# A change to a kernel

A Trainium2 kernel in raw Bass. Each change is traced through the code before it is run; then its result is given, and at the end why.

## The inputs

From the reference program:

~~~python
D_MODEL = 1024
BATCH = 1
SEQ = 256
DEPTH = 1
HEAD_DIM = 64
SB_HEADS = 4
DSA_HEADS = 4
NSA_HEADS = 4
BRANCH_WIDTH = 4 * HEAD_DIM
IDX_HEADS = 4
IDX_DIM = 64
DSA_TOPK = 256
CMP_LEN = 32
CMP_STRIDE = 16
CMP_HIDDEN = 128
SEL_LEN = 64
SEL_TOPN = 16
WINDOW = 512
N_MEM = 256
MEM_HEADS = 4
MEM_HEAD_DIM = 64
D_FF = ((8 * D_MODEL + 3 * 256 - 1) // (3 * 256)) * 256
Q_BLOCK = 128
ROPE_THETA = 10000.0
RMS_EPS = 1e-6
FORCED_SCORE = 1e4
IN_SPLITS = (
    ('q_a', SB_HEADS * HEAD_DIM), ('k_a', SB_HEADS * HEAD_DIM), ('v_a', SB_HEADS * HEAD_DIM),
    ('q_b', DSA_HEADS * HEAD_DIM), ('k_b', HEAD_DIM), ('v_b', HEAD_DIM),
    ('q_idx', IDX_HEADS * IDX_DIM), ('k_idx', IDX_DIM), ('w_idx', IDX_HEADS),
    ('q_c', NSA_HEADS * HEAD_DIM), ('k_cmp', HEAD_DIM), ('v_cmp', HEAD_DIM),
    ('k_sel', HEAD_DIM), ('v_sel', HEAD_DIM), ('k_win', HEAD_DIM), ('v_win', HEAD_DIM),
    ('g_c', NSA_HEADS * 3),
    ('g_merge', 3 * D_MODEL),
)
FOX_HEADS = 8
def setup_inputs(seed=0):
    out = dict(first_inputs(seed))
    for name, value in second_inputs(seed + 1).items():
        if name != "x":
            out[name + "_2"] = value
    return out
def setup_inputs(seed=0):
    import zlib
    import numpy as np
    out = dict(_drawn_inputs(seed))
    spreads = {}
    factors = {'cmp_pos_k': 8.0,
     'cmp_pos_v': 3.814,
     'norm_mem_q': 8.0,
     'norm_mem_kv': 6.516,
     'q_norm_gain_2': 8.0,
     'k_norm_gain_2': 8.0,
     'fox_out_gain_2': 8.0,
     'ret_out_gain_2': 8.0}
    for name, (base, spread) in spreads.items():
        noise = np.random.default_rng([zlib.crc32(name.encode()), seed]).standard_normal(out[name].shape)
        drawn = base * np.exp(spread * noise) if base else spread * noise
        out[name] = __import__('jax').numpy.asarray(drawn.astype(out[name].dtype))
    for name, factor in factors.items():
        out[name] = (out[name] * factor).astype(out[name].dtype)
    return out
~~~

## The kernel

This version passes the check below. Parts that the changes do not touch are left out, as marked.

~~~python
from contextlib import ExitStack
import numpy as np
import concourse.bass as bass
from concourse import mybir
F32 = mybir.dt.float32
F32R = mybir.dt.float32r
ALU = mybir.AluOpType
ACT = mybir.ActivationFunctionType
X = mybir.AxisListType.X
P = 128
T = 256
NT = T // P
# ... lines 13 to 73 left out
def plan():
# ... lines 75 to 82 left out
    for i in range(2, 16):
        blocks += [("mlp_in", i), ("mlp_out", i - 2)]
    blocks += [("mlp_out", 14), ("mlp_out", 15)]
# ... lines 86 to 105 left out
    def block(*b, evac_now=True, ahead=True, hidden_first=False, between=None):
# ... lines 107 to 120 left out
        if evac_now and b[0] not in ("up", "out", "mem_o", "ffn_out", "out2", "mlp_out"):
# ... lines 122 to 290 left out
    for i in range(1, 11):
# ... lines 292 to 302 left out
        if i == 8:
            add("ada_bias", 0, 12)
            add("mod", 0)
# ... lines 306 to 313 left out
    after = {0: [], 1: [("rope2", 0)], 2: [("diag", 4)], 3: [("rstd_row", 4), ("rope2", 1)],
             4: [("turn_ret", 0), ("turn_ret", 1)],
             5: [("turn_ret", 2), ("turn_ret", 3), ("forget",), ("final_norm",)],
             6: [("log_f",), ("fox_square", 0)], 7: [("forget_sum",), ("fox_norm", 0)],
             8: [("fox_square", 1), ("ret_scores", 0), ("ret_scores", 1)],
             9: [("fox_norm", 1)],
# ... lines 320 to 333 left out
    steps([("turn_p", 20), ("turn_p", 21), ("scores", 22), ("scores", 23), ("mix_scale", 0, 1), ("mix_tanh", 0),
           ("mix_gate", 0, 0), ("ada_bias", 12, 20), ("mod", 1)])
# ... lines 336 to 355 left out
    rounds(where["mlp_out", 0])
    add("rstd_row", 6)
    split(where["mlp_out", 0])
# ... lines 359 to 361 left out
    for i in range(2, 16):
# ... lines 363 to 370 left out
        rounds(where["mlp_out", i - 1])
        if i > 2:
            evac(where["mlp_in", i])
        block("mlp_out", i - 2)
# ... lines 375 to 381 left out
    block("mlp_out", 14)
    block("mlp_out", 15)
# ... lines 384 to 422 left out
def weight_stream(w):
# ... lines 424 to 434 left out
    of = dict(
# ... lines 436 to 443 left out
        mlp_out=lambda j: whole_rows(w["w_mlp_out_2"][0], j), ada=ada,
# ... lines 445 to 451 left out
def two_blocks_kernel(nc, d, stream, consts_dram, out_dram):
    parts, blocks, where, raw_order = plan()
    table = [step for part in parts.values() for step in part]
    with ExitStack() as ctx:
        names = {}
        def sb(stack, name, shape, dt=F32):
            return stack.enter_context(nc.sbuf_tensor("sb_" + name, shape, dt))
        def sem(name):
            if name not in names:
                names[name] = ctx.enter_context(nc.semaphore(name))
            return names[name]
# ... lines 463 to 470 left out
        mod = sb(ctx, "mod", [P, 48])
# ... lines 472 to 528 left out
        banks = [ctx.enter_context(nc.psum_tensor(f"bank{b}", [P, 512], F32)) for b in range(8)]
# ... lines 530 to 559 left out
        def shaped(flat, what, s=None):
            kind = what[0]
            if kind in ("up", "out", "ffn_out", "out2", "mlp_out", "mem_o"):
# ... lines 563 to 579 left out
        lease, uses, fills = {}, [0] * 8, [0] * 8
        turn_of = {"stream": 0, "score": 0, "turn": 0}
        POOL = {"stream": (0, 1), "score": (4, 5), "turn": (6, 7)}
        def wait_filled(eng, key):
            b, n, _ = lease[key]
            eng.wait_ge(filled[b], n)
            return banks[b]
        def free(ins, key):
            return ins.then_inc(freed[lease[key][0]], 1)
        def wait_evacuated(eng, key):
            b, _, n = lease[key]
            eng.wait_ge(freed[b], n)
# ... lines 592 to 621 left out
        def _(pe):
            def claim(key, bank):
# ... lines 624 to 629 left out
                lease[key] = (bank, fills[bank] + 1, uses[bank])
                stay_warm(banks[bank], IDLE.get(key, 0))
                return banks[bank]
            def stay_warm(ps, n):
                for _ in range(n):
                    nc.tensor.matmul(ps[:, 0:P], ones[:, :], ones[:, :], start=True, stop=True)
            def fill(ins, key):
                b = lease[key][0]
                fills[b] += 1
                ins.then_inc(filled[b], 1)
            pe.wait_ge(sem("ones_set"), 1)
            def product(out, terms):
                n = len(terms)
                for i, (a_hi, a_lo, b_hi, b_lo) in enumerate(terms):
                    nc.tensor.matmul(out, a_hi, b_hi, start=(i == 0), stop=False)
                    nc.tensor.matmul(out, a_hi, b_lo, start=False, stop=False)
                    last = nc.tensor.matmul(out, a_lo, b_hi, start=False, stop=(i == n - 1))
                return last
            def step(outs, k, pairs, opens=(0,)):
                for i, (out, (a_hi, a_lo), (b_hi, b_lo)) in enumerate(zip(outs, *pairs)):
                    nc.tensor.matmul(out, a_hi, b_hi, start=(k == 0 and i in opens), stop=False,
                                     skip_group_check=True)
                    nc.tensor.matmul(out, a_hi, b_lo, start=False, stop=False, skip_group_check=True)
                    last = nc.tensor.matmul(out, a_lo, b_hi, start=False, stop=(k == KD - 1), skip_group_check=True)
                return last
            def weights(s):
                if s >= 2:
                    pe.wait_ge(sem("lo_ready"), s)
                w = blocks[s]
                return shaped(place(hi, s), w, s), shaped(place(lo, s), w, s)
            def half(n, cut):
                return range(n) if cut is None else range(n // 2 * cut, n // 2 * (cut + 1))
            def by_token(s, key, bank, x_hi, x_lo, n, ready=None, cut=None):
                ps = banks[lease[key][0]] if cut else claim(key, bank)
                w_hi, w_lo = weights(s)
                if ready is not None:
                    for k in half(KD, cut):
                        ready(k)
                        last = step([ps[:, t * n:t * n + n] for t in range(NT)], k, (
                            [(x_hi[:, k, t * P:t * P + P], x_lo[:, k, t * P:t * P + P]) for t in range(NT)],
                            [(w_hi[:, k, :], w_lo[:, k, :])] * NT))
                    return last
                for t in half(NT, cut):
                    tok = slice(t * P, t * P + P)
                    last = product(ps[:, t * n:t * n + n], [
                        (x_hi[:, k, tok], x_lo[:, k, tok], w_hi[:, k, :], w_lo[:, k, :]) for k in range(KD)])
                return last
            def by_feature(s, key, bank, x_hi, x_lo, ready=None, cut=None, wide=0):
                ps = banks[lease[key][0]] if cut else claim(key, bank)
                w_hi, w_lo = weights(s)
                if ready is not None:
                    for k in half(KD, cut):
                        ready(k)
                        last = step([ps[:, m * T:m * T + T] for m in range(2)], k, (
                            [(w_hi[:, k, m * P:m * P + P], w_lo[:, k, m * P:m * P + P]) for m in range(2)],
                            [(x_hi[:, k, :], x_lo[:, k, :])] * 2))
                    return last
                if wide:
                    f = slice(0, P)
                    rows = [x[:, :, :].rearrange("p k t -> p (k t)") for x in (x_hi, x_lo)]
                    for k in range(KD):
                        n = T + 2 if k < wide else T
                        step([ps[:, 0:n]], k, ([(w_hi[:, k, f], w_lo[:, k, f])], [[x[:, k * T:k * T + n] for x in rows]]))
                for m in range(1, 2) if wide else half(2, cut):
                    f = slice(m * P, m * P + P)
                    last = product(ps[:, m * T:m * T + T], [
                        (w_hi[:, k, f], w_lo[:, k, f], x_hi[:, k, :], x_lo[:, k, :]) for k in range(KD)])
                return last
            def accumulate(s, cut, group, x_hi, x_lo, k0, first, last_one):
                w_hi, w_lo = weights(s)
                def bank_of(c):
                    return OUT2_BANK[c] if group == "out2" else c
                for c in half(4, cut):
                    key = (group, c)
                    ps = claim(key, bank_of(c)) if first and key not in lease else banks[bank_of(c)]
                    for m in range(2):
                        f = slice((2 * c + m) * P, (2 * c + m + 1) * P)
                        out = ps[:, m * T:m * T + T]
                        for k in range(2):
                            x1, x2 = x_hi[:, k0 + k, :], x_lo[:, k0 + k, :]
                            nc.tensor.matmul(out, w_hi[:, k, f], x1, start=(first and k == m == 0), stop=False,
                                             skip_group_check=True)
                            nc.tensor.matmul(out, w_hi[:, k, f], x2, start=False, stop=False, skip_group_check=True)
                            last = nc.tensor.matmul(out, w_lo[:, k, f], x1, start=False, stop=last_one and k == 1,
                                                    skip_group_check=True)
                    if last_one and c < 3:
                        fill(last, key)
                return last, (group, 3)
            def take(s, cut=None):
                kind, j = blocks[s][0], blocks[s][-1]
                key = ("block", s)
                if kind == "proj2" and PROJ2_BLOCKS[j][0] == FF:
                    ps = claim(key, "stream")
                    w_hi, w_lo = weights(s)
                    last = product(ps[0:FH, 0:T], [
                        (w_hi[:, k, :], w_lo[:, k, :], u_hi[:, k, :], u_lo[:, k, :]) for k in range(KD)])
                elif kind == "proj" and j == 8:
                    ps = claim(key, "stream")
                    w_hi, w_lo = weights(s)
                    last = product(ps[0:TAIL, 0:T], [
                        (w_hi[:, k, :], w_lo[:, k, :], u_hi[:, k, :], u_lo[:, k, :]) for k in range(KD)])
                elif kind in ("proj", "proj2"):
                    n = 0 if kind == "proj" else 5
                    bank = j if kind == "proj" and j < 4 else j + 1 if kind == "proj2" and j < 3 else "stream"
                    ready = half_of_first if s == 1 else split_of(n) if j == (kind == "proj2") else None
                    if kind == "proj" and j < 2:
                        last = by_feature(s, key, bank, u_hi, u_lo, ready)
                    else:
                        last = by_token(s, key, bank, u_hi, u_lo, width(s), ready, cut)
                elif kind == "gate":
                    last = by_feature(s, key, "stream", u_hi, u_lo, None, cut)
                elif kind == "mem_k":
                    last = by_feature(s, key, "score", mem_t_hi, mem_t_lo, split_of(1))
                elif kind == "mem_q":
                    last = by_feature(s, key, 1, u_hi, u_lo, split_of(2), cut)
                elif kind == "ffn_in":
                    last = by_feature(s, key, j if j < 2 else "score", u_hi, u_lo, split_of(3) if j == 0 else None, cut, 7 if j in (2, 4, 7) else 0)
                elif kind == "mlp_in":
                    return mlp_in(s, j, cut)
                elif kind == "up":
                    return up(s, j, cut)
                else:
                    if kind == "out":
                        if j == 0:
                            claim((kind, 0), 0)
                        pe.wait_ge(sem("merged_split"), j + 1)
                        args = (merged_hi, merged_lo, 2 * j, j == 0, j == 3)
                    elif kind == "out2":
                        wait_evacuated(pe, ("turn_mixed", j))
                        part = mixed[:, int(j < 2)]
                        args = (part[:, 0], part[:, 1], 2 * (j % 2), j == 2, j == 1)
                    elif kind == "mem_o":
                        claim((kind, 0), 0)
                        for t in range(NT):
                            wait_evacuated(pe, ("turn_mem", t))
                        args = (mem_t_hi, mem_t_lo, 0, True, True)
                    else:
                        n = 11 if kind == "ffn_out" else 16
                        pe.wait_ge(sem("hidden_ready"), 2 * j + 2 if kind == "ffn_out" else 22 + j + 1)
                        args = (hid_hi, hid_lo, 2 * (j % 2), j == 0, j == n - 1)
                    last, key = accumulate(s, cut, kind, *args)
                    if not args[4] and cut != 0:
                        used_at[s] = ("block_used", sum(x[0] == "block_used" for x in used_at.values()) + 1)
                        last.then_inc(sem("block_used"), 1)
                        return
                if cut == 0:
                    return
                fill(last, key)
                used_at[s] = (key,)
                used_at[PROJ2_0] = (("shift", 5),)
            def mlp_in(s, j, cut):
                if j >= RAW_MLP:
                    if j == RAW_MLP:
                        pe.wait_ge(sem("u6_lo"), KD)
                    key = ("block", s)
                    last = by_feature(s, key, MLP_BANK[3 * (j % 2)][0], u_hi, u_lo, None, cut,
                                      7 if j in (6, 9) else 0)
                    if cut != 0:
                        fill(last, key)
                        used_at[s] = (key,)
                    return
                w_hi, w_lo = weights(s)
                keys = [("mlp", j, m) for m in range(2)]
                if j == 0:
                    outs = [claim(keys[m], MLP_BANK[0][m]) for m in range(2)]
                    pe.wait_ge(sem("shift_lo"), KD + 1)
                    for k in range(KD):
                        pe.wait_ge(sem("raw6_lo"), k + 1)
# ... lines 798 to 812 left out
            def mem_v(i):
# ... lines 814 to 817 left out
                ps = banks[0]
# ... lines 819 to 874 left out
            def ssq_cols(n, c=None):
                ps = banks[lease["ssq_cols", n][0]] if c else claim(("ssq_cols", n), "turn")
# ... lines 877 to 939 left out
            def pv_stick(hd):
# ... lines 941 to 945 left out
                o0 = banks[O_BANK[0]][:, HD * hd:HD * hd + HD]
                o1 = banks[O_BANK[0]][:, HD * (4 + hd):HD * (4 + hd) + HD]
# ... lines 948 to 973 left out
            def cmp_product(i, part):
                key = ("cmp_hidden", i)
                w = shaped(raw_ready(pe, ("cmp_w1", i)), ("cmp_w1", i))
                ps = banks[lease[key][0]] if part else claim(key, "turn")
# ... lines 978 to 1054 left out
            def pv(u):
# ... lines 1056 to 1058 left out
                if ("o", g) not in lease:
# ... lines 1060 to 1065 left out
                for m in range(2):
                    at = HD * {"b": 4 * t + 2 * i + m, "c": 2 * i + m, "mem": 4 * t + 2 * i + m, "fox": 2 * i + m}[kind]
                    for kt in range(keys):
# ... lines 1069 to 1074 left out
                        last = nc.tensor.matmul(banks[O_BANK[g]][:, at:at + HD], p, v,
# ... lines 1076 to 1135 left out
            def ret_pv(hd):
# ... lines 1137 to 1142 left out
                o0, o1 = (banks[O_BANK[8 + t]][:, RD * hd:RD * hd + RD] for t in range(NT))
# ... lines 1144 to 1163 left out
        def _(act):
# ... lines 1165 to 1253 left out
            def shift(i):
                act.wait_ge(sem("mod_ready"), i + 1)
                if i:
                    nc.scalar.copy(wide_hi[:, :, T:T + 2], mod[:, 24:32].unsqueeze(2).broadcast_to([P, KD, 2])) \
                        .then_inc(sem("shift_hi"), 1)
                for k in range(0 if i else KD):
                    nc.scalar.activation(shift_hi[:, k, :], ones[:, :], ACT.Copy, scale=mod[:, k:k + 1]) \
# ... lines 1261 to 1264 left out
            def u_norm(n, k):
                act.wait_ge(sem(f"u{n}_scaled"), k + 1)
                at = 24 * (n - 5) + k
                nc.scalar.activation(u_hi[:, k, :], scaled[:, k % 4, :], ACT.Identity, bias=mod[:, at:at + 1]) \
# ... lines 1269 to 1422 left out
        def _(dve):
# ... lines 1424 to 1428 left out
            tt, ts, stt = nc.vector.tensor_tensor, nc.vector.tensor_scalar, nc.vector.scalar_tensor_tensor
# ... lines 1430 to 1489 left out
            def hidden(s):
# ... lines 1491 to 1499 left out
                elif kind == "mlp_in":
# ... lines 1501 to 1509 left out
                    if j >= 2:
                        wait_used(dve, where["mlp_out", j - 2])
# ... lines 1512 to 1523 left out
            def u_split(n, c):
# ... lines 1525 to 1527 left out
                for k in (2 * c, 2 * c + 1):
                    dve.wait_ge(sem(part + "_hi"), k + 1)
                    up, dst = u_of(n)
                    stt(dst[:, k, :], source_of(n)[:, k, :], gain_col(n, k), f32(up[:, k, :]), ALU.mult,
                        ALU.subtract).then_inc(sem(part + "_lo"), 1)
            def shift(i):
                if i:
                    dve.wait_ge(sem("shift_hi"), KD + 1)
                    tt(wide_lo[:, :, T:T + 2], mod[:, 24:32].unsqueeze(2).broadcast_to([P, KD, 2]),
                       f32(wide_hi[:, :, T:T + 2]), ALU.subtract).then_inc(sem("shift_lo"), 1)
                for k in range(0 if i else KD):
                    dve.wait_ge(sem("shift_hi"), k + 1)
                    stt(shift_lo[:, k, :], ones[:, :], mod[:, k:k + 1], f32(shift_hi[:, k, :]), ALU.mult,
                        ALU.subtract).then_inc(sem("shift_lo"), 1)
            def evac_raw(n):
# ... lines 1543 to 1546 left out
                for t in range(NT):
                    last = stt(proj2[:, t, c:c + 256], ps[:, t * T:t * T + T], rstd[:, 5, t:t + 1],
# ... lines 1549 to 1558 left out
            def rstd_of(n):
                key = ("ssq_cols", n)
                ps = wait_filled(dve, key)
                if n == 5:
                    s = ps[:, 0:2 * NT].rearrange("p (t w) -> p w t", w=2)
                    link(ts(mean_square[:, 4, :], s[:, 0, :], 1.0 / D, EPS, ALU.mult, ALU.add))
                    ins = stt(mean_square[:, 5, :], mean_square[:, 4, :], EPS, s[:, 1, :], ALU.mult, ALU.add)
# ... lines 1566 to 1574 left out
            def u_norm(n, k):
# ... lines 1576 to 1584 left out
                stt(u_lo[:, k, :], scaled[:, k % 4, :], mod[:, at:at + 1], f32(u_hi[:, k, :]), ALU.add,
                    ALU.subtract).then_inc(sem(f"u{n}_lo"), 1)
            def u_scale(n, k):
# ... lines 1588 to 1594 left out
                stt(scaled[:, k % 4, :], h[:, k, :], root, rstd_bc[:, ROW_SLOT[n], :], ALU.mult, ALU.mult) \
                    .then_inc(sem(f"u{n}_scaled"), 1)
            turned = [0]
            def wait_turn_hi(key):
                turned[0] += 1
                dve.wait_ge(sem("turn_hi"), turned[0])
                return banks[lease[key][0]]
# ... lines 1602 to 1616 left out
            def weigh_cols():
                gain = cols[:, COL_AT["norm_final"]:COL_AT["norm_final"] + KD]
                nc.vector.memset(weigh[:, :, 0], 1.0)
                link(stt(weigh[:, :, 1], gain, 1.0 / D, gain, ALU.mult, ALU.mult))
# ... lines 1621 to 1644 left out
            def stick(hd):
# ... lines 1646 to 1652 left out
                free(stt(z, ps[:, 0:3 * P], SCALE, cst("strict"), ALU.mult, ALU.add), ("stick", hd))
                wait_evacuated(dve, ("stick", hd))
                nc.vector.engine_nop().then_inc(sem("stick_masked"), 1)
                for i in range(2 if b else 0):
                    dve.wait_ge(sem("log_ready"), hd + i)
                    stt(prob_t[:, i, 0:3 * P], masked[:, i, 0:3 * P], 0.0, prob[:, i, 0:3 * P], ALU.max, ALU.add) \
                        .then_inc(sem("softplus_ready"), 1)
            def suffix(hd):
# ... lines 1661 to 1663 left out
                stt(z, ps[:, 0:3 * P], -1.0, z, ALU.mult, ALU.add).then_inc(sem("stick_summed"), 1)
# ... lines 1665 to 1715 left out
            def cmp_hid():
# ... lines 1717 to 1720 left out
                link(stt(hid_t[:, :, 0:NC], hid_t[:, :, 0:NC], 1.0, hid_x[:, :, 0:NC], ALU.add, ALU.mult))
# ... lines 1722 to 1724 left out
            def cmp_scores():
# ... lines 1726 to 1728 left out
                for t in range(NT):
                    mask = cst("cmpneg")[:, t * NC:t * NC + NC].unsqueeze(1).broadcast_to([P, 4, NC])
                    last = stt(cmp_s[:, t, :, :], src[:, t, :, 0:NC], SCALE, mask, ALU.mult, ALU.add)
# ... lines 1732 to 1754 left out
            def scores(u):
# ... lines 1756 to 1772 left out
                free(stt(dst, src, 1.0 if kind == "fox" else SCALE, mask.unsqueeze(1).broadcast_to([P, 2, n]),
# ... lines 1774 to 1792 left out
                    dve.wait_ge(sem("exp_done"), EXP_ORDER[u] + 1)
                    free(nc.vector.engine_nop(), ("scores", u))
            def o_mem_(t):
                dve.wait_ge(sem("pv_done"), 18 + 2 * t)
                r = rden[:, 12:16, :].rearrange("p u s -> p (u s)")
                if t == 0:
                    for u in (14, 15):
                        free(nc.vector.engine_nop(), ("scores", u))
                    inverse_den(12, 4)
                key = ("o", GROUP["mem"](t))
                free(o_tile(o_mem[:, t, :], banks[lease[key][0]], r, t), key)
            def o_group(g):
                key = ("o", g)
                if g == 1:
                    ps = wait_filled(dve, key)
                    for t in range(NT):
                        last = tt(o_rows[:, t, 512:768].rearrange("p (h c) -> p h c", h=4),
                                  ps[:, t * 256:t * 256 + 256].rearrange("p (h c) -> p h c", h=4),
                                  over(cmp_d[:, 4 * t:4 * t + 4], HD), ALU.mult)
                    free(last, key)
                    return
                done = {0: 4, 3: 8, 4: 12, 2: 16, 8: 24, 6: 28, 7: 32}[g]
                dve.wait_ge(sem("pv_done"), done)
                if g in (0, 2, 8):
                    ps = banks[O_BANK[g]]
                if g == 0:
                    free(ts(o_rows[:, :, 0:256], ps[:, :].rearrange("p (t c) -> p t c", t=NT), 0.5, None, ALU.mult),
                         key)
                elif g in (3, 4):
                    t = g - 3
                    r = inverse_den(4 + 4 * t, 4)
                    link(tt(rden[:, 4 + 4 * t:8 + 4 * t, :], rden[:, 4 + 4 * t:8 + 4 * t, :],
                            gate_c[:, t, :, 1:3], ALU.mult))
                    x = spare.rearrange("p (m c) -> p m c", c=HD)
                    free(tt(x, banks[O_BANK[g]][:, :].rearrange("p (m c) -> p m c", c=HD), over(r, HD), ALU.mult),
                         key)
                    wait_evacuated(dve, key)
                    x = spare.rearrange("p (h s c) -> p h s c", h=4, s=2)
                    dst = o_rows[:, t, 512:768].rearrange("p (h c) -> p h c", h=4)
                    link(tt(dst, dst, x[:, :, 0, :], ALU.add))
                    tt(dst, dst, x[:, :, 1, :], ALU.add).then_inc(sem("branch_c_done"), 1)
                    dve.wait_ge(sem("branch_c_done"), t + 1)
                elif g == 2:
                    r = inverse_den(0, 4)
                    link(ts(r, r, 0.5, None, ALU.mult))
                    for t in range(NT):
                        last = o_tile(o_rows[:, t, 256:512], ps, r, t)
                    free(last, key)
                elif g in (6, 7):
                    t = g - 6
                    if t == 0:
                        for c in range(8):
                            wait_evacuated(dve, ("turn_fox", c))
                    r = inverse_den(16 + 4 * t, 4)
                    free(tt(fox_out[:, t, 0:512].rearrange("p (m c) -> p m c", c=HD),
                            banks[O_BANK[g]][:, :].rearrange("p (m c) -> p m c", c=HD), over(r, HD), ALU.mult), key)
                else:
                    for t in range(NT):
                        free(nc.vector.tensor_copy(ret_rows[t], banks[O_BANK[8 + t]][:, :]), ("o", 8 + t))
            def merge(i, c):
                j = UP_ORDER[i]
                key = ("up", j, c)
                ps = wait_filled(dve, key)
                g = gates[:, 8 * j + 2 * c:8 * j + 2 * c + 2, :].rearrange("p m n -> p (m n)")
                dst = merged[:, c, :]
                x = (dst, part_of(c), part_of(c + 4))[i]
                if i == 2 and c >= 2:
                    dve.wait_ge(sem("branch_merged"), c - 1)
                dve.wait_ge(sem("gate_ready"), 4 * j + c + 1)
                free(stt(x, g, 1.0, ps[:, :], ALU.add, ALU.mult), key)
            def merge_sum(c):
                wait_evacuated(dve, ("up", UP_ORDER[2], c))
                dve.wait_ge(sem("branch_merged"), c + 1)
                dst = merged[:, c, :]
                tt(dst, dst, part_of(c + 4), ALU.add).then_inc(sem("all_merged"), 1)
            def merged_lo_(c):
                dve.wait_ge(sem("merged_hi_ready"), c + 1)
                two = slice(2 * c, 2 * c + 2)
                tt(merged_lo[:, two, :].rearrange("p m n -> p (m n)"), merged[:, c, :],
                   f32(merged_hi[:, two, :].rearrange("p m n -> p (m n)")), ALU.subtract) \
                    .then_inc(sem("merged_split"), 1)
            def residual(i, c):
                key = (("out", "mem_o", "ffn_out", "out2", "mlp_out")[i], c)
                ps = wait_filled(dve, key)
                if i == 0 and c == 0:
                    for n in range(2):
                        dve.wait_ge(sem(f"x{n}_loaded"), 16)
                x, two = ps[:, :].rearrange("p (m n) -> p m n", m=2), slice(2 * c, 2 * c + 2)
                if i < 3:
                    free(tt(h[:, two, :], h[:, two, :], x, ALU.add), key)
                    return
                for m in range(2):
# ... lines 1885 to 1890 stand in the diff
                for k in range(KD):
                    at = COL_AT["norm_final"] + k
                    last = stt(h[:, k, :], h[:, k, :], cols[:, at:at + 1], rstd_bc[:, ROW_SLOT[4], :],
                               ALU.mult, ALU.mult)
                link(last)
            def ada(j):
                x = shaped(raw_ready(dve, ("ada", j)), ("ada", j))
                if j == 0:
                    dve.wait_ge(sem("c_ready"), 1)
                for m in range(2):
                    ins = stt(x[:, m, :], x[:, m, :], 1.0, c_row[:, :], ALU.mult, ALU.mult,
                              accum_out=mod[:, 2 * j + m:2 * j + m + 1])
                ins.then_inc(sem("ada_ready"), 1)
            def ada_bias(j0, j1):
                dve.wait_ge(sem("ada_ready"), j1)
                c = COL_AT["b_ada"]
                some = slice(2 * j0, 2 * j1)
                link(tt(mod[:, some], mod[:, some], cols[:, c + 2 * j0:c + 2 * j1], ALU.add))
            def modulation(i):
                new = mod[:, 24 * i + 8:24 * i + 16]
                if i == 0:
                    gain = cols[:, COL_AT["norm_final"]:COL_AT["norm_final"] + KD]
                    ins = stt(scale1[:, i, :], new, 1.0, gain, ALU.add, ALU.mult)
                else:
                    ins = ts(scale1[:, i, :], new, 1.0, None, ALU.add)
                ins.then_inc(sem("mod_ready"), 1)
                dve.wait_ge(sem("mod_ready"), i + 1)
            def squares(x, scratch, dst, n, last=True):
                link(tt(scratch, x, x, ALU.mult))
                link(nc.vector.tensor_reduce(dst, scratch.rearrange("p (h c) -> p h c", c=n), X, ALU.add))
                ins = ts(dst, dst, n * EPS, None, ALU.add)
                if last:
                    ins.then_inc(sem("head_squares"), 1)
            def fox_square(s):
                c = (FQ, FK)[s]
                wait_evacuated(dve, ("block", where["proj2", PROJ2_LAST[c]]))
                for t in range(NT):
                    squares(proj2[:, t, c:c + 512], masked[:, t, :], fstat[:, s, FH * t:FH * t + FH], HD, t == 1)
                dve.wait_ge(sem("head_squares"), s + 1)
            def fox_norm(s):
                dve.wait_ge(sem("head_rstd"), s + 1)
                dve.wait_ge(sem("gains_loaded"), 16 * 5)
                root = HD ** 0.5
                if s == 0:
                    ts(gain_q, gain_q, SCALE * root, None, ALU.mult)
                    link(ts(gain_k, gain_k, root, None, ALU.mult))
                gain = (gain_q, gain_k)[s].unsqueeze(1).broadcast_to([P, FH, HD])
                for t in range(NT):
                    x = proj2[:, t, (FQ, FK)[s]:(FQ, FK)[s] + 512].rearrange("p (h c) -> p h c", c=HD)
                    dst = aug[:, t, s, :, 0:HD]
                    link(tt(dst, x, over(fstat[:, s, FH * t:FH * t + FH], HD), ALU.mult))
                    last = tt(dst, dst, gain, ALU.mult)
                last.then_inc(sem("aug_ready"), 1)
            def forget():
                key = ("forget",)
                ps = wait_filled(dve, key)
                dve.wait_ge(sem("gains_loaded"), 16 * 5)
                free(tt(logit[:, :, :], ps[:, 0:NT * FH].rearrange("p (t h) -> p t h", t=NT),
                        b_forget.unsqueeze(1).broadcast_to([P, NT, FH]), ALU.add), key)
                wait_evacuated(dve, key)
            def log_f():
                dve.wait_ge(sem("soft_ready"), 1)
                stt(soft[:, :, :], logit[:, :, :], 0.0, soft[:, :, :], ALU.min, ALU.subtract) \
                    .then_inc(sem("log_f_ready"), 1)
                nc.vector.memset(aug[:, :, 0, :, HD], 1.0)
                nc.vector.memset(aug[:, :, 1, :, HD + 1], 1.0)
            def forget_sum():
                key = ("forget_sum",)
                ps = wait_filled(dve, key)
                x = ps[:, 0:NT * FH].rearrange("p (t h) -> p t h", t=NT)
                nc.vector.tensor_copy(aug[:, :, 0, :, HD + 1], x)
                free(ts(aug[:, :, 1, :, HD], x, -1.0, None, ALU.mult), key)
                wait_evacuated(dve, key)
                nc.vector.engine_nop().then_inc(sem("aug_ready"), 1)
            def rope2(s):
                wait_evacuated(dve, ("block", where["proj2", PROJ2_LAST[(RQ, RK)[s]]]))
                for t in range(NT):
                    x = proj2[:, t, (RQ, RK)[s]:(RQ, RK)[s] + 512].rearrange("p (h a c) -> p h a c", h=RH, a=2)
                    a, b = (masked[:, i, :].rearrange("p (h a c) -> p h a c", h=RH, a=2) for i in range(2))
                    cs, sn, ns = (cst(w)[:, 64 * t:64 * t + 64] for w in ("cos2", "sin2", "nsin2"))
# ... lines 1971 to 1989 left out
                else:
                    wait_evacuated(dve, ("o", 6 + t))
                    squares(fox_rows[t], proj2[:, t, FK:FK + 512], fstat[:, 3 + t, 0:FH], HD)
            def mix_scale(part, t):
                i = 3 + t if part else 2
                n = HD if part else RD
                dve.wait_ge(sem("head_rstd"), i + 1)
                x = fox_rows[t] if part else ret_rows[t]
                r = fstat[:, i, 0:FH] if part else fstat[:, i, RH * t:RH * t + RH]
                heads_x = x.rearrange("p (h c) -> p h c", c=n)
                link(tt(heads_x, heads_x, over(r, n), ALU.mult))
                gain = out_gain[:, 0:512] if part else out_gain[:, 512:1024]
                link(stt(x, x, 0.5 * float(np.sqrt(n)), gain, ALU.mult, ALU.mult))
            def mix_gate(part, t):
                dve.wait_ge(sem("mix_tanh"), 1 + part)
                x = fox_rows[t] if part else ret_rows[t]
                if part:
                    last = stt(x, proj2[:, t, FOG:FOG + 512], 1.0, x, ALU.add, ALU.mult)
                else:
                    th = proj2[:, t, RQ:RQ + 512]
                    link(stt(th, th, 1.0, proj2[:, t, RG:RG + 512], ALU.add, ALU.mult))
                    last = tt(x, x, th, ALU.mult)
                last.then_inc(sem("mix_done"), 1)
            run({"first_round": first_residue, "round_half": half_residue, "residue": residue, "evac": evac, "scale": scale, "hidden": hidden, "u_split": u_split,
                 "ssq_sum": ssq_sum, "rstd": rstd_of, "diag": diag_of, "u_norm": u_norm, "shift": shift,
                 "evac_raw": evac_raw, "turn_o": turn_o, "turn_mem": turn_mem,
                 "turn_mixed": turn_mixed, "weigh_cols": weigh_cols, "rope1": rope1, "stick": stick, "suffix": suffix,
                 "index": index, "topk": topk, "turn_cmp": turn_cmp, "cmp_hidden": cmp_hidden, "cmp_hid": cmp_hid,
                 "cmp_scores": cmp_scores, "gates_c": gates_c_, "turn_cmp_p": turn_cmp_p, "scores": scores, "turn_p": turn_p,
                 "o_group": o_group, "merge": merge, "merge_sum": merge_sum, "merged_lo": merged_lo_, "residual": residual,
                 "o_mem": o_mem_, "scores_read": scores_read,
                 "final_norm": final_norm, "ada": ada, "ada_bias": ada_bias, "mod": modulation,
                 "fox_square": fox_square, "fox_norm": fox_norm, "forget": forget, "log_f": log_f, "forget_sum": forget_sum,
                 "rope2": rope2, "ret_scores": ret_scores, "mix": mix, "mix_scale": mix_scale, "mix_gate": mix_gate})
        @block.sync
        def _(sp):
            def load(dst, src, signal):
                sp.dma_start(dst, src).then_inc(sem(signal) if isinstance(signal, str) else signal, 16)
            half = NCOLS + KD * T // 2
            for i, n in enumerate((slice(0, half), slice(half, NCOLS + KD * T))):
                load(hx[:, n], d["x"][:, n], f"x{i}_loaded")
                for c in (2 * i, 2 * i + 1):
                    quarter = slice(512 * c, 512 * c + 512)
                    load(raw[:, 0, quarter], stream[0, :, quarter], f"first{c}_loaded")
            for i in range(2):
                n = slice(BLOCK // 2 * i, BLOCK // 2 * (i + 1))
                load(raw[:, 1, n], stream[1, :, n], f"half{i}_loaded")
            for i, what in enumerate(raw_order):
                if i >= RAW:
                    before = raw_order[i - RAW]
                    if before == ("split", 0):
                        sp.wait_ge(sem("first_lo"), 4)
                    elif before[0] == "split":
                        sp.wait_ge(sem("lo_ready"), before[1])
                    elif before[0] == "ada":
                        sp.wait_ge(sem("ada_ready"), before[1] + 1)
                    else:
                        wait_filled(sp, ("cmp_hidden", before[1]))
                b = blocks[what[1]] if what[0] == "split" else what
                n = KD * width(what[1]) if what[0] == "split" else BLOCK
                if i >= 2:
                    load(raw[:, i % RAW, 0:n], stream[i, :, 0:n], raw_loaded[i % RAW])
                if i == 2:
                    load(const[:, 0:P], consts_dram[:, 0:P], "ident_loaded")
                if i == 5:
                    load(c_row[:, :], d["c_2"].rearrange("a c -> (a c)").partition_broadcast(P), "c_loaded")
                if i == 4:
                    load(const[:, P:DECAY_AT], consts_dram[:, P:DECAY_AT], "const_loaded")
                if b == ("out", 2):
                    sp.wait_ge(sem("branch_merged"), 4)
                    load(mem_t[:, :, :], d["mem"], "mem_loaded")
                if i == 5:
                    for m in range(2):
                        load(w2k[:, m, :], d["cmp_w2_k"][0], "w2_loaded")
                    load(w2v[:, :], d["cmp_w2_v"][0], "w2_loaded")
                if b == ("ffn_in", 7):
                    sp.wait_ge(sem("hidden_ready"), 1)
                    for dst, src in ((gain_q, d["q_norm_gain_2"][0]), (gain_k, d["k_norm_gain_2"][0]),
                                     (b_forget, d["b_forget_2"][0]),
                                     (out_gain[:, 0:512], d["fox_out_gain_2"][0].rearrange("h c -> (h c)")),
# ... lines 2070 to 2080 stand in the diff
    nc = bacc.Bacc("TRN2", target_bir_lowering=False, num_devices=1,
                   dynamic_dma_scratch_size=8192)
    arrays, d = {}, {}
    for name in SMALL:
        a = np.ascontiguousarray(inputs[name])
        arrays[f"in_{name}"] = a
        d[name] = nc.dram_tensor(f"in_{name}", a.shape, mybir.dt.from_np(a.dtype), kind="ExternalInput").ap()
    x = np.concatenate([columns_of(inputs), feature_major(inputs["x"]).reshape(P, -1)], 1)
    for name, a in (("x", x), ("mem", feature_major(inputs["mem"]))):
        arrays[f"in_{name}"] = a
        d[name] = nc.dram_tensor(f"in_{name}", a.shape, F32, kind="ExternalInput").ap()
    arrays["in_stream"] = weight_stream(inputs)
    stream = nc.dram_tensor("in_stream", arrays["in_stream"].shape, F32, kind="ExternalInput").ap()
    arrays["in_constants"] = constants()
    consts_dram = nc.dram_tensor("in_constants", (P, CONSTS), F32, kind="ExternalInput").ap()
    out = nc.dram_tensor("out", (P, KD, T), F32, kind="ExternalOutput").ap()
    two_blocks_kernel(nc, d, stream, consts_dram, out)
    r = run_bass_kernel_spmd(nc, [arrays], core_ids=[0])
    return np.ascontiguousarray(r.results[0]["out"].transpose(2, 1, 0)).reshape(1, T, D)
~~~

## The check

Each version is built for the chip and then run in the instruction-level simulator with its race detector on. The run must end, and the outputs must be finite and agree with the reference within bounds. A version can fail by a data race, a semaphore race, a deadlock, NaN or inf, wrong values, a read of memory that it has not written, or a refusal by the build. The simulator fills memory that was never written with NaN and refuses most reads of bytes that still belong to an earlier tile.

## Change 1, to the kernel above

~~~diff
--- before.py
+++ after.py
@@ -1885,6 +1885,8 @@
                     k = 2 * c + m
                     gate = mod[:, 24 * (i - 3) + 16 + k:24 * (i - 3) + 17 + k]
                     last = stt(h[:, k, :], x[:, m, :], gate, h[:, k, :], ALU.mult, ALU.add)
+                    if k == 6 and i == 4:
+                        last.then_inc(sem("tail_done"), 1)
                 free(last, key)
             def final_norm():
                 wait_evacuated(dve, ("rstd_row", 4))
@@ -2070,11 +2072,15 @@
                                      (out_gain[:, 512:1024], d["ret_out_gain_2"][0].rearrange("h c -> (h c)"))):
                         load(dst, src.partition_broadcast(P), "gains_loaded")
                     load(decays[:, :], consts_dram[:, DECAY_AT:CONSTS], "decays_loaded")
-            for c in range(4):
+            for c in range(3):
                 two = slice(2 * c, 2 * c + 2)
                 wait_evacuated(sp, ("mlp_out", c))
                 load(out_dram[:, two, :], h[:, two, :], "stored")
-            sp.wait_ge(sem("stored"), 16 * 4)
+            sp.wait_ge(sem("tail_done"), 1)
+            load(out_dram[:, 6, :], h[:, 6, :], "stored")
+            wait_evacuated(sp, ("mlp_out", 3))
+            load(out_dram[:, 7, :], h[:, 7, :], "stored")
+            sp.wait_ge(sem("stored"), 16 * 5)
 def kernel(**inputs):
     import concourse.bacc as bacc
     from concourse.bass_utils import run_bass_kernel_spmd
~~~

### Trace

1. Hunks in order.
 - `residual`: after the `stt` for feature tile `k`, when `k == 6 and i == 4`, that instruction gets `then_inc(sem("tail_done"), 1)`. This touches one new semaphore; the operands are unchanged.
 - Tail of the sync block: the store loop shrinks from four trips to three. `h[:, 6, :]` is then stored after a wait on `tail_done`, and `h[:, 7, :]` after the `("mlp_out", 3)` release. The last wait becomes `16 * 5`.

2. When does the new increment fire? `key = (("out", "mem_o", "ffn_out", "out2", "mlp_out")[i], c)`, so `i == 4` is `mlp_out`. With `k = 2 * c + m`, the trips are c=0: k=0,1; c=1: k=2,3; c=2: k=4,5; c=3: k=6,7. Only c=3, m=0 meets the test, and cases `i < 3` return before the loop. For `i == 3` (`out2`) the test is false. One residual per output bank gives one increment, so `tail_done` goes 0 to 1. The scheduling lines for the residual steps are left out, but `filled` and `freed` counts already rest on one residual per key.

3. Does one instruction now carry two increments? At c=3, `last` for k=6 receives `tail_done`. The loop then runs m=1 and rebinds `last` to the k=7 instruction, and `free(last, key)` attaches `freed[3]` to that one. Each instruction carries one increment, so the question closes on the rebinding.

4. Is the semaphore available under that name on both engines? `sem(name)` creates it at first call and returns `names[name]` afterwards. The vector function and the sync function use the identical string, no printed line uses `tail_done` elsewhere, and nothing printed clears it. It adds one semaphore. The Trainium skill gives 256 hardware semaphores per core; the full list of names is partly left out, so the total cannot be formed, but growth is one.

5. Stores by hand. c=0: `two` is 0:2, wait on `freed[0]`, store; c=1: 2:4; c=2: 4:6. Then tile 6 and tile 7 singly. Eight tiles are covered once, with no gap and no overlap. Each trip adds 16 to `stored`: 16, 32, 48, 64, 80. The final wait is 80, which equals 16 * 5.

6. Could the shared `stored` semaphore be met early? The Trainium skill warns that two DMAs in flight on one semaphore can fill an intermediate count. Here the only wait is for 80, the sum of all five full increments, so no subset meets it. Closed by `sp.wait_ge(sem("stored"), 16 * 5)`.

7. May the tile 6 store read stale data? Its writer is `last = stt(h[:, k, :], x[:, m, :], gate, h[:, k, :], ...)` at k=6. The increment rides on that engine instruction, and the Trainium skill says engine-attached updates fire on completion. So `wait_ge(tail_done, 1)` orders the write before the DMA is issued. At that moment the vector engine may be writing `h[:, 7, :]`, which is a different range of T=256 fp32, 1 KiB further along each partition. The store reads only `h[:, 6, :]`, so there is no overlap.

8. Could a later write hit tile 6 while it is being stored? The next vector instruction of this residual writes k=7 only. In the printed code `final_norm` also writes `h`, but it waits on `("rstd_row", 4)` and is scheduled at the entry 5 list of `after`, long before `mlp_out`. The final residual is therefore the last writer.

9. Tile 7: `wait_evacuated(sp, ("mlp_out", 3))` waits for `freed[3]` to reach the leased count, incremented by the k=7 instruction itself. The lease was recorded when the tensor engine claimed bank 3 (`bank_of(c)` returns c for `mlp_out`). The wait is thus tighter on its writer than a two-tile store would need.

10. Can the extra wait hang? The k=6 instruction precedes k=7 in the same residual and needs only `wait_filled(dve, key)`. Nothing printed on the vector engine waits for a store, so sync waiting on it makes no cycle. All input loads stand before this tail in the sync function, so the wait delays none of them.

11. Operand legality: `out_dram` is `(P, KD, T)`, and integer index 6 or 7 gives [128, 256], matching `h[:, 6, :]`. Both are fp32, so there is no cast on the sync queue, and the last dimension is contiguous at 1 KiB. 128 partitions lead both sides, and indices 6 and 7 lie below KD=8.

12. Weighing: the riskiest new access is the early read of `h[:, 6, :]` beside the write of tile 7. It closes on the increment attached to the k=6 `stt` and on the disjoint slices. Counts, shapes and coverage agree, and no fault was found. The forecast is that the version passes.

Verdict before the run: it passes the check (chance of passing: 95 in 100).

### Result

The version passed the check.

## Why change 1 passed

A near version failed with a data race:

~~~text
PsumBankConflict: PSUM bank conflict (core 0): DVE READ(bank3) and the earlier PE WRITE(bank3) both use PSUM bank 3, partitions 0-31, and nothing orders them: the earlier instruction is PE instruction #6100 and engine DVE is only synchronized with PE instructions through #6094.
Prior Instruction I-6788 :  PE Matmult out=[dt.float32@bank3_set+256:[[512, 128], [1, 256]]] in=[dt.float32r@sb_hid_hi_set+768:[[1024, 128], [1, 256]], dt.float32r@sb_lo_set+1920:[[6528, 128], [1, 128]]] start_tensor_calc=False stop_tensor_calc=True tile_size=(128, 128) tile_position=(0, 0)  update:S[bank3_filled]++1
[cut]
~~~

From that version to this one:

~~~diff
--- before.py
+++ after.py
@@ -713,6 +713,4 @@
                             last = nc.tensor.matmul(out, w_lo[:, k, f], x1, start=False, stop=last_one and k == 1,
                                                     skip_group_check=True)
-                        if group == "mlp_out" and last_one and c == 3 and m == 0:
-                            last.then_inc(sem("tail_filled"), 1)
                     if last_one and c < 3:
                         fill(last, key)
@@ -1876,17 +1874,4 @@
             def residual(i, c):
                 key = (("out", "mem_o", "ffn_out", "out2", "mlp_out")[i], c)
-                if i == 4 and c == 3:
-                    dve.wait_ge(sem("tail_filled"), 1)
-                    ps = banks[lease[key][0]]
-                    for m in range(2):
-                        k = 2 * c + m
-                        if m:
-                            wait_filled(dve, key)
-                        last = stt(h[:, k, :], ps[:, m * T:m * T + T], mod[:, 24 * (i - 3) + 16 + k:24 * (i - 3) + 17 + k],
-                                   h[:, k, :], ALU.mult, ALU.add)
-                        if m == 0:
-                            last.then_inc(sem("tail_done"), 1)
-                    free(last, key)
-                    return
                 ps = wait_filled(dve, key)
                 if i == 0 and c == 0:
@@ -1901,4 +1886,6 @@
                     gate = mod[:, 24 * (i - 3) + 16 + k:24 * (i - 3) + 17 + k]
                     last = stt(h[:, k, :], x[:, m, :], gate, h[:, k, :], ALU.mult, ALU.add)
+                    if k == 6 and i == 4:
+                        last.then_inc(sem("tail_done"), 1)
                 free(last, key)
             def final_norm():
~~~

The place most likely to break is the early hand-over of tile 6. The version moves up only the output store; it does not move up the read of PSUM. `residual` still runs `ps = wait_filled(dve, key)` before either `stt`, and for `("mlp_out", 3)` the increment behind that wait is `fill(last, key)` on the last matmul of both halves of bank 3. So no matmul of this group is writing the bank when the vector engine reads it. `tail_done` then rides on the k=6 `stt`, the writer of `h[:, 6, :]`, and the k=7 `stt` writes a disjoint slice.

The near version waited on `tail_filled`, attached to the last m=0 matmul, and read columns 0 to 255 while the m=1 matmuls filled columns 256 to 511. Each m has two k and three matmuls, six in all. That fits the message: DVE is synchronized through #6094, and #6100, writing `bank3_set+256` with stop set, is six later.

The deciding rule is in the PSUM skill page and agrees with the message: engines must be ordered per bank and quadrant, even at disjoint columns. On a chip the near version could raise `PSUM_COLLISION`; not run there.

The trace in hindsight. The forecast was right. Steps 7 and 9 decided it: each store waits on the instruction that writes its tile. Step 10 names the wait that keeps the PSUM read late, `wait_filled(dve, key)`, but only for deadlock; no step asks about bank 3, the hazard the near version met. Recounted: 1 increment of `tail_done`, 5 stores, 80 on `stored`, 1 KiB per partition for each tile. The last sentence of step 9 is false: the old two-tile store waited on the same `("mlp_out", 3)` release, so the wait for tile 7 is no tighter, only unchanged; nothing in the verdict rests on it. Steps 2 and 8 lean on left-out scheduling lines, for one residual per bank and for `final_norm` coming before `mlp_out`; the pass supports both in the simulator.

To carry over. When half of a PSUM bank's result is to leave early, check whether the change advances the read of the bank or only the store of the SBUF result: the read must still be ordered against every matmul into that bank and quadrant, disjoint columns or not.
